# A change to a kernel

A Trainium2 kernel in Tile. Each change is traced through the code before it is run; then its result is given, and at the end why.

## The inputs

From the reference program:

~~~python
D_MODEL = 1024
BATCH = 1
SEQ = 512
DEPTH = 2
CHUNK = 64
Q_BLOCK = 128
N_EVEN = (DEPTH + 1) // 2
N_ODD = DEPTH // 2
DN_ALPHA = (2.0 * DEPTH) ** 0.25
DN_BETA = (8.0 * DEPTH) ** -0.25
LN_EPS = 1e-5
RMS_EPS = 1e-6
GLA_HEADS = 4
GLA_DK = 64
GLA_DV = 128
GLA_GATE_RANK = 16
GLA_TAU = 16.0
GLA_QK = GLA_HEADS * GLA_DK
GLA_V = GLA_HEADS * GLA_DV
GLA_SPLITS = (GLA_QK, GLA_QK, GLA_V, GLA_V, GLA_GATE_RANK)
GLA_IN = sum(GLA_SPLITS)
GLA_OFFSETS = tuple(int(o) for o in np.cumsum(GLA_SPLITS)[:-1])
RW_HEADS = 8
RW_N = 64
RW_W = RW_HEADS * RW_N
RW_DECAY_RANK = 64
RW_A_RANK = 64
RW_GATE_RANK = 160
RW_GN_EPS = 64e-5
RW_SPLITS = (RW_W, RW_W, RW_W, RW_DECAY_RANK, RW_A_RANK, RW_GATE_RANK)
RW_IN = sum(RW_SPLITS)
RW_OFFSETS = tuple(int(o) for o in np.cumsum(RW_SPLITS)[:-1])
EVEN_IN = GLA_IN + RW_IN
EVEN_MIX = GLA_V + RW_W
MLA_HEADS = 16
MLA_NOPE = 64
MLA_ROPE = 32
MLA_V = 64
MLA_Q_RANK = 768
MLA_KV_RANK = 256
MLA_MIX = MLA_HEADS * MLA_V
~~~

The reference program's inputs, by name, type and shape:

~~~text
x: float32 [1, 512, 1024]
positions: int32 [1, 512]
even_w_in: float32 [1, 1024, 3376]
gla_gate_w2: float32 [1, 16, 256]
gla_gate_b: float32 [1, 256]
gla_norm_g: float32 [1, 128]
rwkv_mu: float32 [1, 1824]
rwkv_w0: float32 [1, 512]
rwkv_w2: float32 [1, 64, 512]
rwkv_a0: float32 [1, 512]
rwkv_a2: float32 [1, 64, 512]
rwkv_g2: float32 [1, 160, 512]
rwkv_k_k: float32 [1, 512]
rwkv_k_a: float32 [1, 512]
rwkv_r_k: float32 [1, 8, 64]
rwkv_ln_g: float32 [1, 512]
rwkv_ln_b: float32 [1, 512]
even_w_out: float32 [1, 1024, 1024]
mla_w_in: float32 [1, 1024, 1056]
mla_q_norm_g: float32 [1, 768]
mla_w_q_b: float32 [1, 768, 1536]
mla_kv_norm_g: float32 [1, 256]
mla_w_kv_b: float32 [1, 256, 2048]
mla_w_out: float32 [1, 1024, 1024]
ffn_w_gate_up: float32 [2, 1024, 5632]
ffn_w_down: float32 [2, 2816, 1024]
ln_g: float32 [2, 2, 1024]
ln_b: float32 [2, 2, 1024]
~~~

## The kernel

This version passes the check below. Parts that the changes do not touch are left out, as marked.

~~~python
import math
import numpy as np
import concourse.bass as bass
import concourse.tile as tile
from concourse import mybir
F32 = mybir.dt.float32
F32R = mybir.dt.float32r
I32 = mybir.dt.int32
U32 = mybir.dt.uint32
AF = mybir.ActivationFunctionType
ALU = mybir.AluOpType
AX = mybir.AxisListType
PSUM = bass.MemoryType.PSUM
P = 128
S = 512
D = 1024
NK = D // P
CH = 64
# ... lines 19 to 28 left out
WID = [512, 512, 512, 512, 384, 384]
GROUPS = [(sum(WID[:j]), n) for j, n in enumerate(WID)]
class Cols:
    def __init__(self):
        self.off, self.parts, self.n = {}, [], 0
    def add(self, name, a):
        a = np.asarray(a)
        if a.ndim == 1:
            a = a.reshape(-1, P).T
        assert a.shape[0] == P, (name, a.shape)
        self.off[name] = (self.n, a.shape[1])
        self.parts.append(a)
        self.n += a.shape[1]
    def array(self):
        return np.ascontiguousarray(np.concatenate(self.parts, axis=1).astype(np.float32, copy=False))
def make_consts():
    c = Cols()
    p = np.arange(P)
    c.add("ident", np.eye(P))
# ... lines 48 to 66 left out
    tiles = [list(range(wl, wl + 64)) + list(range(al, al + 64)),
             list(range(gl, gl + 128)),
             list(range(gl + 128, gl + 160)) + list(range(glr, glr + 16))]
# ... lines 70 to 80 left out
def wblocks(w, tiles, width):
    K = w.shape[0]
    out = np.zeros((len(tiles), P, K // P, width), w.dtype)
    for i, cols in enumerate(tiles):
# ... lines 85 to 89 left out
def layout(inp):
    g = {k: np.asarray(v) for k, v in inp.items()}
    A = {}
    x = g["x"][0]
    A["x"] = np.ascontiguousarray(x)
    A["xT"] = np.ascontiguousarray(x.T)
    A["pos"] = np.ascontiguousarray(g["positions"])
    we = g["even_w_in"][0]
    A["w_even"] = wblocks(we, even_cols(), P)
    A["w_eo"] = kblocks(g["even_w_out"][0])
    A["w_mo"] = kblocks(g["mla_w_out"][0])
    rng = lambda a, n=P: list(range(a, a + n))
    for i in range(2):
        gu = g["ffn_w_gate_up"][i]
        for j, (c, n) in enumerate(GROUPS):
            b = np.stack([gu[:, c:c + n], gu[:, HID + c:HID + c + n]], axis=1)
            A[f"w_gu{i}{j}"] = np.ascontiguousarray(b.reshape(NK, P, 2 * n))
        A[f"w_dn{i}"] = kblocks(g["ffn_w_down"][i])
    wi = g["mla_w_in"][0]
    A["w_mi"] = wblocks(wi, [rng(QR), rng(QR + P)] + [rng(P * j) for j in range(6)], P)
    A["w_kpe"] = wblocks(wi, [rng(QR + KVR, 32)], 32)
# ... lines 111 to 113 left out
    A["w_q"] = wblocks(wq, nope + pe, P)
# ... lines 115 to 117 left out
    A["w_k"] = wblocks(wkv, [kn[256 * r:256 * r + 256] for r in range(4)], 256)
    A["w_v"] = np.ascontiguousarray(wkv[:, vv].reshape(2, P, 1024))
    t = np.arange(S)[None, :] // CH - 2 * np.arange(4)[:, None]
    A["bar"] = np.stack([(t == 0) * 1.0, (t == 1) * -1e30]).astype(np.float32)
    A["lng"] = np.ascontiguousarray(g["ln_g"].reshape(4, D))
    A["lnb"] = np.ascontiguousarray(g["ln_b"].reshape(4, D))
# ... lines 124 to 129 left out
    A["w_sm"] = sm
# ... lines 131 to 142 left out
    v.add("lnp", np.full((P, 1), 8 * math.log(2.0), np.float32))
# ... lines 144 to 147 left out
    A["vecs"] = v
    return A
class Ctx:
    @classmethod
    def of(cls, **k):
        c = cls()
        c.__dict__.update(k)
        return c
def gemm3(nc, out, wh, wl, xh, xl, first, last):
    nc.tensor.matmul(out, lhsT=wh, rhs=xh, start=first, stop=False)
    nc.tensor.matmul(out, lhsT=wh, rhs=xl, start=False, stop=False)
    nc.tensor.matmul(out, lhsT=wl, rhs=xh, start=False, stop=last)
def split(nc, h, l, src, eng=None):
    c = nc.scalar.copy(h, src)
    (eng or nc.vector).tensor_tensor(l, in0=src, in1=h, op=ALU.subtract)
    return c
def load_w(g, src, n, pool=None, eng=None):
# ... lines 165 to 167 left out
    nc.sync.dma_start(w[:, :n], src)
    h = pool.tile([P, 1024], F32R, tag="wh", name="wh", bufs=2)
    l = pool.tile([P, 1024], F32R, tag="wl", name="wl", bufs=2)
    split(nc, h[:, :n], l[:, :n], w[:, :n], eng)
    return h, l
def half_w(g, src, tag=None):
    nc = g.nc
    w = g.tp.tile([P, 512], F32, tag="w", name="w", bufs=3)
    h, l = (g.T(tag, n, dt=F32R) if tag else g.tp.tile([P, 512], F32R, tag=n, name=n, bufs=3) for n in ("wh", "wl"))
    nc.sync.dma_start(w, src)
    nc.scalar.copy(h, w)
    nc.gpsimd.tensor_tensor(l, in0=w, in1=h, op=ALU.subtract)
# ... lines 180 to 182 left out
def even_mixer(g, xh, xl, big, big2):
    nc = g.nc
    C, V = g.C, g.V
    tp = g.tp
    def T(tag, name, shape=(P, S), dt=F32):
        n = int(np.prod(shape[1:]))
        t = tp.tile([P, S], dt, tag=tag, name=name, bufs=g.slots[tag])[:, :n]
        if len(shape) == 3:
            t = t.rearrange("p (a b) -> p a b", b=shape[2])
        elif len(shape) == 4:
            t = t.rearrange("p (a b c) -> p a b c", b=shape[2], c=shape[3])
        return t
    def small(tag, shape, bufs=2):
        return tp.tile(list(shape), F32, tag=tag, name=tag, bufs=bufs)
    def ps(tag, n=""):
        return g.pp.tile([P, S], F32, tag=tag, name=f"ps_{tag[0]}{n}", bufs=g.banks[tag])
    g.T, g.small, g.ps = T, small, ps
    g.cb = ['c0', 'c1', 'c2', 'c2']
    def proj(i):
        ws = [half_w(g, g.I["w_even"][i][:, 512 * q:512 * q + 512]) for q in range(2)]
        o = ps("g")
        for k in range(NK):
            h, l = ws[k // 4]
            ks = slice(k % 4 * P, k % 4 * P + P)
            gemm3(nc, o, h[:, ks], l[:, ks], xh[:, k], xl[:, k], k == 0, k == NK - 1)
# ... lines 208 to 213 left out
    g.acc = [big[:, 3072:3584], big[:, 3584:4096]]
# ... lines 215 to 217 left out
    def load_x(k):
        t = T("S0", "xt")
        nc.sync.dma_start(t, g.I["xT"][k * P:(k + 1) * P, :])
        split(nc, xh[:, k], xl[:, k], t)
    def load_first(j, half):
        w, h, l = T("L", "fw"), T("S1", "fwh", dt=F32R), T("S2", "fwl", dt=F32R)
        nc.sync.dma_start(w, g.I["w_even"][j][:, half * 512:half * 512 + 512])
        split(nc, h, l, w)
        fw[j, half] = h, l
    first = [ps("g"), ps("g"), ps("c0")]
    for half in range(2):
# ... lines 229 to 232 left out
        for k in range(4 * half, 4 * half + 4):
            for j in range(3):
                h, l = fw[j, half]
                ks = slice(k % 4 * P, k % 4 * P + P)
                gemm3(nc, first[j], h[:, ks], l[:, ks], xh[:, k], xl[:, k], k == 0, k == NK - 1)
    g.load_consts()
    nc.sync.dma_start(wsm, g.I["w_sm"])
# ... lines 240 to 245 left out
    shift(first[0], *mu("mu_wa"), wa)
    nc.scalar.activation(wa[:64], wa[:64], AF.Tanh)
    g.sg = big2[:, 0, :S]
    shift(first[1], *mu("mu_g"), g.sg)
    nc.scalar.activation(g.sg, g.sg, AF.Sigmoid)
    o = first[2]
    g.sg2 = big2[:, 0, S:]
    nc.scalar.copy(g.sg2[32:48], o[32:48])
# ... lines 254 to 273 left out
    st = [Ctx() for i in range(4)]
    g.slow = 2.5
    def rproj(i):
        e = st[i]
        e.sw, e.av = sw[i], av[i]
        e.kT, e.rT, e.vT = T(f"S{i % 3}", "kT"), T(f"S{i % 3}", "rT"), T("E", "vT")
        for j, (t, n) in enumerate(((e.kT, "mu_k"), (e.rT, "mu_r"), (e.vT, "mu_v"))):
# ... lines 281 to 288 left out
    def gemms():
        yield 0
        for o in "0 1 2 k 3 v g".split():
# ... lines 292 to 320 left out
    def w_out():
        while not {"proj", "o0", "o1"} <= done:
            yield 1
        w = g.I["w_eo"]
        acc = [ps(t) for t in ("g", "g", "c1", "c1")]
        def part(t, k, wt, first, last):
            ts_ = slice(t * P, t * P + P)
            gemm3(nc, acc[t], xh[:, k, ts_], xl[:, k, ts_], *wt, k == first, k == last)
        def half(n, kb, tag=None):
            return [half_w(g, w[n, kb][:, 512 * q:512 * q + 512], tag) for q in range(2)]
        for kb in (2, 3, 0, 1):
            ws = half(0, kb)
            for q in range(2):
                k = 2 * kb + q
                while (f"o{k - 4}" if k > 3 else "oa") not in done:
                    yield 1
                split(nc, xh[:, k], xl[:, k], st[k - 4].out if k > 3 else g.oa[k])
# ... lines 338 to 341 left out
        nc.scalar.dma_start(x, g.I["x"].rearrange("(t p) d -> p t d", p=P))
        bs = g.cp.tile([P, 4, 2, 6], F32, tag="bs", name="bs", bufs=2)
        for t in range(4):
            residual(nc, x[:, t], acc[t], bs[:, t], 0)
        acc = [ps(t) for t in ("c0", "c0", "c2", "l")]
        norm = Norm(g, 0, x, bs)
        ws = {2 * kb + q: w for kb in (2, 3, 0, 1) for q, w in enumerate(half(1, kb, "S1" if kb > 1 else "S2"))}
        for t in range(4):
            for k in (4, 5, 6, 7, 0, 1, 2, 3):
                part(t, k, ws[k], 4, 3)
            residual(nc, x[:, t], acc[t], bs[:, t], 1)
            norm.scale(t)
            if t < 2:
                norm.turn(t, "g")
# ... lines 356 to 362 left out
def behind(g, ins, first):
    g.tc.add_manual_dep(ins.ins, first.ins.name, mybir.DependencyInfo(mybir.DependencyClass.NoSync, mybir.DependencyReason.DATA),
# ... lines 365 to 370 left out
    at = [0.0] * len(streams)
    mult = [1, 0.9, 0.7, 0.8, 1.5, 0.7, 1.6, 1]
    live = set(range(len(streams)))
# ... lines 374 to 388 left out
def rwkv_prep(g, e, i):
    nc = g.nc
    C, V, T, ps = g.C, g.V, g.T, g.ps
# ... lines 392 to 395 left out
    nc.vector.tensor_tensor(Wm, in0=cs, in1=e.sw, op=ALU.subtract)
# ... lines 397 to 406 left out
    nc.tensor.matmul(pss, lhsT=C("ones64"), rhs=sq, start=True, stop=True)
# ... lines 408 to 412 left out
    e.AR = AR = g.tp.tile([P, 2, S], F32, tag="AR", name="AR", bufs=2)
# ... lines 414 to 425 left out
    def tr(src):
        o = ps(g.cb[i], i)
        for j in range(4):
            nc.tensor.transpose(out=o[:, j * P:(j + 1) * P], in_=src[:, j * P:(j + 1) * P], identity=C("ident"))
        return o
    M = {}
    for src, n in ((Bt, "b"), (Kt, "k")):
        ma, mr = T(f"S{i % 3}", "Ma" + n, (P, 8, CH)), T(f"S{i % 3}", "Mr" + n, (P, 8, CH))
        def masked(h, ov):
            nc.vector.tensor_tensor(ma[:, 4 * h:4 * h + 4], in0=ov[:, :, 0], in1=bc(C("mS")[:, :CH].unsqueeze(1), [P, 4, CH]), op=ALU.mult)
            nc.vector.tensor_tensor(mr[:, 4 * h:4 * h + 4], in0=ov[:, :, 1], in1=bc(C("mS")[:, CH:].unsqueeze(1), [P, 4, CH]), op=ALU.mult)
        o = {}
        for hh in halves(g, i):
            o.update((h, ps(g.cb[i], i)) for h in hh)
            for c in range(NCH):
                for h in hh:
                    hs, cs_ = slice(64 * h, 64 * h + 64), slice(64 * (c % 2), 64 * (c % 2) + 64)
                    nc.tensor.matmul(o[h][cs_, (c // 2) * P:(c // 2 + 1) * P], lhsT=src[hs, c * CH:(c + 1) * CH],
# ... lines 444 to 447 left out
        if n == "b":
            tm = ss.rearrange("p (u t) -> p u t", t=CH)
            nc.vector.tensor_tensor(tm, in0=ma, in1=bc(C("m16").unsqueeze(1), [P, 8, CH]), op=ALU.mult)
# ... lines 451 to 462 left out
    nc.vector.tensor_tensor(e.Vt.rearrange("p (u v) -> p u v", v=CH), in0=ov, in1=bc(mn.unsqueeze(2), [P, 8, CH]), op=ALU.subtract)
    nc.scalar.copy(e.Btt, tr(Bt))
    nc.scalar.copy(e.Ktt, tr(Kt))
# ... lines 466 to 469 left out
    nc.tensor.matmul(pb, lhsT=C("ones64"), rhs=bq, start=True, stop=True)
# ... lines 471 to 480 left out
    for h in range(2):
        nc.scalar.copy(e.AM[h][:, :, 1, :], o.rearrange("p (h j v) -> p h j v", h=2, v=CH)[:, h])
    yield 2
def halves(g, i):
    return ((0, 1),) if g.banks[g.cb[i]] > 1 else ((0,), (1,))
# ... lines 486 to 489 left out
def bounce_in(g, src, dst):
    nc = g.nc
    d = g.dp.tile([8, 16, 8, 16], F32, tag="di", name="di", bufs=2)
    nc.sync.dma_start(d.rearrange("q r u t -> (q r) (u t)"), src.rearrange("p u t -> p (u t)"))
    for q in range(8):
        nc.sync.dma_start(dst[8 * q:8 * q + 8], d[q].transpose([1, 0, 2]))
def bounce_out(g, src, dst):
    nc = g.nc
    d = g.dp.tile([8, 8, 16, 16], F32, tag="do", name="do", bufs=4)
    nc.sync.dma_start(d.rearrange("q u r t -> (q u) (r t)"), src.rearrange("p r t -> p (r t)"))
    for q in range(8):
        nc.sync.dma_start(dst[16 * q:16 * q + 16], d[q].transpose([1, 0, 2]))
def rwkv_chunks(g, e, i):
    nc = g.nc
    C, T, ps, small, M = g.C, g.T, g.ps, g.small, e.M
# ... lines 505 to 520 left out
    m16 = bc(C("m16").rearrange("p (b t) -> p b t", t=16).unsqueeze(1), [P, 8, 4, 16])
    for d, s in ((D, Dc), (Dt, Dct)):
        nc.vector.tensor_tensor(d.rearrange("p u (b t) -> p u b t", t=16), in0=bc(s.unsqueeze(2), [P, 8, 4, 16]), in1=m16, op=ALU.mult)
    def off(nm):
        nc.vector.tensor_tensor(No, in0=M["ab"], in1=bc(C(nm).unsqueeze(1), [P, 8, CH]), op=ALU.mult)
# ... lines 526 to 532 left out
    nc.scalar.copy(W, prod(No, D))
# ... lines 534 to 539 left out
    nc.scalar.copy(W, prod(No, D))
# ... lines 541 to 544 left out
    for h in range(2):
# ... lines 546 to 551 left out
        nc.scalar.copy(x.rearrange("p j a n -> p (j a n)"), o)
# ... lines 553 to 574 left out
    def state_finish(par, ov, sel):
        nc.vector.tensor_tensor(sel(GT), in0=ov[:, :, 0, :], in1=bc(C("eye64").unsqueeze(1), [P, 4, CH]), op=ALU.add)
# ... lines 577 to 582 left out
    def out_finish(par, ov, sel):
        nc.vector.tensor_tensor(sel(RR), in0=ov[:, :, 0, :],
                                in1=e.R.rearrange("p (j q n) -> p j q n", q=2, n=CH)[:, :, par, :], op=ALU.add)
        nc.scalar.copy(sel(e.Y), ov[:, :, 1, :])
# ... lines 587 to 606 left out
def rwkv_out(g, e, i):
    nc = g.nc
    C, V, T, ps = g.C, g.V, g.T, g.ps
# ... lines 610 to 613 left out
    nc.tensor.matmul(pv, lhsT=C("ones64"), rhs=sq, start=True, stop=True)
# ... lines 615 to 635 left out
def gla_begin(g, pz):
    nc = g.nc
    V, T = g.V, g.T
    L = [Ctx(), Ctx()]
    for i, e in enumerate(L):
# ... lines 641 to 645 left out
        nc.vector.scalar_tensor_tensor(z, in0=z, scalar=0.0, in1=m, op0=ALU.min, op1=ALU.subtract)
# ... lines 647 to 651 left out
def gla_projections(g, L, proj, done):
    nc = g.nc
    T = g.T
    g.v, g.gate = [], []
    def keys():
        for i, e in enumerate(L):
# ... lines 658 to 660 left out
            nc.scalar.copy(e.k, proj(16 + 2 * i))
            yield 5 * g.slow
        done.add("gk")
    def plain(dst, c, name):
        for i in range(4):
            t = T("L" if name == "gv" else "S1", name)
            nc.scalar.copy(t, proj(c + i))
# ... lines 668 to 671 left out
def gla_scores(g, L):
    nc = g.nc
    C, T, ps = g.C, g.T, g.ps
    acc = [a.rearrange("p (c t) -> p c t", t=CH) for a in g.acc]
    for a in acc:
        nc.gpsimd.memset(a, 0.0)
    for n, m in enumerate((0, 32, 16, 8, 4, 2, 1)):
        msk = bc((C("eye64") if m == 0 else C(f"lv{m}")).unsqueeze(1), [P, NCH, CH]).bitcast(U32)
        for i, e in enumerate(L):
            if m == 0:
                ql, kl = e.q, e.k
            else:
# ... lines 684 to 688 left out
                nc.vector.tensor_tensor(dd[:, :, 1], in0=b3[:, :, 1], in1=ref, op=ALU.subtract)
                nc.vector.tensor_tensor(dd[:, :, 0], in0=ref, in1=b3[:, :, 0], op=ALU.subtract)
# ... lines 691 to 700 left out
            nc.vector.copy_predicated(cols(acc[i]), cols(msk), cols(o.rearrange("p (c t) -> p c t", t=CH)))
            yield 2.5
def gla_states(g, L):
    nc = g.nc
    C, T, ps = g.C, g.T, g.ps
# ... lines 706 to 708 left out
    def turn(h, o, i, one):
        if h:
            nc.tensor.transpose(out=o, in_=i, identity=one)
        else:
            nc.tensor.matmul(o, lhsT=i, rhs=one, start=True, stop=True)
    for i, e in enumerate(L):
        ke = T("v", "ke")
        nc.vector.tensor_tensor(ch(ke), in0=bc(ch(e.b)[:, :, CH - 1:CH], [P, NCH, CH]), in1=ch(e.b), op=ALU.subtract)
# ... lines 717 to 719 left out
        for c in range(NCH):
            for h in range(2):
                turn(h, p[hs[1 - h], c * CH:(c + 1) * CH], ke[hs[h], c * CH:(c + 1) * CH], C("ident")[hs[h], hs[h]])
        kt = T("v", "kt", (P, NCH, CH))
        nc.scalar.copy(kt.rearrange("p c t -> p (c t)"), p)
# ... lines 725 to 727 left out
        for r in range(2):
            p = ps("l")
            for j in range(4):
                for h in range(2):
                    turn(h, p[hs[1 - h], j * P:(j + 1) * P], g.v[2 * i + h][:, (4 * r + j) * CH:(4 * r + j + 1) * CH], C("ident"))
            for h in range(2):
                (nc.vector.tensor_copy if h else nc.scalar.copy)(SV[h][r][hs[1 - h]], p[hs[1 - h]].rearrange("p (c v) -> p c v", v=P))
            yield 3
        for r in range(2):
# ... lines 737 to 740 left out
            for c in range(4 * r, min(4 * r + 4, NCH - 1)):
                for h in range(2):
                    st, nx, kv = SV[h][r][hs[h], c % 4], SV[h][(c + 1) // 4][hs[h], (c + 1) % 4], o[hs[h], c % 4 * P:c % 4 * P + P]
                    if c == 0:
                        nc.gpsimd.memset(st, 0.0)
                        nc.scalar.copy(nx, kv)
# ... lines 747 to 751 left out
        for h in range(2):
# ... lines 753 to 755 left out
            nc.gpsimd.tensor_copy(qa[hs[1 - h]].rearrange("p c t -> p (c t)"), g.acc[i][hs[1 - h]])
        yield 2
def gla_silu(g):
    table(g, "natural_log_exp_and_others", [g.nc.scalar.activation(t, t, AF.Silu) for t in g.gate])
def gla_out(g, L):
    nc = g.nc
    C, V, T, ps = g.C, g.V, g.T, g.ps
# ... lines 763 to 765 left out
    for j in range(4):
# ... lines 767 to 773 left out
        nc.scalar.copy(o, p)
# ... lines 775 to 777 left out
    g.oa = [T("L", "go") for hd in range(4)]
    nc.vector.tensor_scalar(ms[:, 0], in0=ms[:, 0], scalar1=1.0 / 128, scalar2=RMS_EPS, op0=ALU.mult, op1=ALU.add)
    rsqrt(g, ms[:, 1], ms[:, 0], ms[:, 2])
    for j in range(4):
        on = out[j]
        nc.vector.tensor_tensor(hv(on), in0=hv(on), in1=bc(ms[:, 1, j].unsqueeze(2), [P, 4, P]), op=ALU.mult)
        pt = ps("c2" if j % 2 else "l")
        for hd in range(4):
            nc.tensor.transpose(out=pt[:, hd * P:(hd + 1) * P], in_=on[:, hd * P:(hd + 1) * P], identity=C("ident"))
        ts_ = slice(j * P, j * P + P)
        for hd in range(4):
            nc.vector.scalar_tensor_tensor(g.oa[hd][:, ts_], in0=pt[:, hd * P:(hd + 1) * P], scalar=V("gla_g"), in1=g.gate[hd][:, ts_],
                                           op0=ALU.mult, op1=ALU.mult)
        yield 3
# ... lines 792 to 798 stand in the diff
    def step(self, ns):
        if self.gen is None:
            return
        self.credit += ns
        while self.credit > 0:
            try:
                self.credit -= next(self.gen)
            except StopIteration as e:
                self.gen, self.result = None, e.value
                return
    def finish(self):
        self.step(1e12)
        return self.result
def residual(nc, x, p, bs, n):
# ... lines 813 to 815 left out
class Norm:
    def __init__(self, g, li, xt, bs, final=None):
        self.g, self.xt, self.bs, self.final = g, xt, bs, final
        self.gb = g.cp.tile([P, 2, D], F32, tag="gb", name="gb")
        g.nc.sync.dma_start(self.gb[:, 0], g.I["lng"][li].partition_broadcast(P))
        g.nc.sync.dma_start(self.gb[:, 1], g.I["lnb"][li].partition_broadcast(P))
    def scale(self, t):
# ... lines 823 to 829 left out
        for c in cols:
            y = self.xt[:, t, c]
            nc.vector.scalar_tensor_tensor(y, in0=y, scalar=mv[:, 0:1], in1=gb[:, 0, c], op0=ALU.subtract, op1=ALU.mult)
        nc.vector.reciprocal(rs, rs)
        for c in cols:
            y = self.xt[:, t, c]
            nc.vector.scalar_tensor_tensor(y, in0=y, scalar=rs, in1=gb[:, 1, c], op0=ALU.mult, op1=ALU.add)
            if self.final is not None:
                nc.sync.dma_start(self.final[t * P:(t + 1) * P, c], y)
    def turn(self, t, tag="s"):
        g, nc = self.g, self.g.nc
        for q in range(2):
            p = g.pp.tile([P, S], F32, tag=tag, name="ps_s", bufs=2)
            for j in range(4):
# ... lines 844 to 855 stand in the diff
    norm = Norm(g, li, xt, bs, final)
    for n in range(2):
        acc = [g.pp.tile([P, S], F32, tag="g", name="ps_g", bufs=4) for t in range(4)]
        def part(t, kb, a, hl):
            for q, (h, l) in enumerate(hl):
                k = 2 * kb + q
                ts_ = slice(t * P, t * P + P)
                gemm3(nc, acc[t], a[q][0][:, ts_], a[q][1][:, ts_], h, l, k == 0, k == nk - 1)
        def halves(h, l):
            return [(h[:, :512], l[:, :512]), (h[:, 512:], l[:, 512:])]
        nl = late if n else 2
        for kb in range(nb - nl):
            hl = halves(*load_w(g, w[n, kb], 1024))
            a = rows(n, kb)
            for t in range(4):
                part(t, kb, a, hl)
                yield 1300, 2 * kb + 1
        hls, as_ = [], []
        for i in range(nl):
            kb = nb - nl + i
            as_.append(rows(n, kb))
            if n == 0:
                hls.append(halves(*load_w(g, w[n, kb], 1024)))
                continue
            r = g.wp.tile([P, 1024], F32, tag="w", name="w", bufs=2)
            nc.sync.dma_start(r, w[n, kb])
            hls.append(park(i))
            for q, (h, l) in enumerate(hls[i]):
                split(nc, h, l, r[:, 512 * q:512 * q + 512])
        for t in range(4):
            for i in range(nl):
                part(t, nb - nl + i, as_[i], hls[i])
# ... lines 888 to 893 stand in the diff
def run(gen):
    while True:
        try:
            next(gen)
        except StopIteration as e:
            return e.value
class Hidden:
    def __init__(self, pool):
        self.pool, self.tiles = pool, {}
    def make(self, i, name="hid", dt=F32):
        return self.pool.tile([P, GROUPS[i][1] // P, S], dt, tag=f"hid{i}", name=name)
    def tile(self, i):
        if i not in self.tiles:
            self.tiles[i] = self.make(i)
        return self.tiles[i]
    def row(self, k):
        i = next(i for i, (c, n) in enumerate(GROUPS) if k < (c + n) // P)
        return self.tile(i)[:, k - GROUPS[i][0] // P]
    def park(self, i):
        t = self.make(i, "park", F32R)
        return [(t[:, 2 * q], t[:, 2 * q + 1]) for q in range(2)]
def ffn(g, i, hid, ep):
    nc = g.nc
    tp = g.tp
    xh, xl = g.xh, g.xl
    def E(name):
        return ep.tile([P, S], F32, tag="e", name=name, bufs=10)
    Sh, Sl = (tp.tile([P, 3, 4, 256], F32R, name=n) for n in ("Sh", "Sl"))
    def place(t, S_, name):
# ... lines 923 to 947 stand in the diff
        count[0] += 1
        if spare and count[0] % 3 == 0:
            if not third:
                third.extend(hid.make(4 + r, "third", F32R).rearrange("p m s -> p (m s)") for r in range(2))
            hl = third
        else:
            hl = [g.wp.tile([P, 1024], F32R, tag=t, name=t, bufs=2) for t in ("wh", "wl")]
# ... lines 955 to 965 stand in the diff
                    for u in range(2):
                        for a in range(2 - b):
                            nc.tensor.matmul(acc[u][:, :n], lhsT=A_[a][:, k, P * u:P * u + P], rhs=w[:, q], start=first and k + a + b == 0,
                                             stop=k + b == 4, skip_group_check=True)
    def blocks(j):
# ... lines 971 to 978 stand in the diff
                b = [t[:, 0:2], t[:, 2:4]]
            for k in range(4):
                nc.sync.dma_start(b[k // 2][:, k % 2], w[4 * r + k][:, q * n:q * n + n])
            out[r, q] = b
        return out, load
    def group(j):
        c, n = GROUPS[j]
# ... lines 986 to 993 stand in the diff
                return {"P1": B11, "P2": B21, "P3": B22}[name]
            if name == "P6":
# ... lines 996 to 1003 stand in the diff
            if name == "P7":
                sub(B12, B22, B12)
                return B12
            sub(T2[k2], B21, T2[k2])
            return T2[k2]
        def add(name, u, x, o=None):
# ... lines 1010 to 1037 stand in the diff
                    d.w = add(name, u, d.u)
                elif name == "P7":
# ... lines 1040 to 1046 stand in the diff
                    nc.vector.tensor_tensor(d.v, in0=d.v, in1=d.u, op=ALU.mult)
        def turn(half):
            for u in range(2):
                y = (e[u].w, e[u].v)[half]
                t = 2 * half + u
                p = g.pp.tile([P, S], F32, tag="s", name="ps_s", bufs=2)[:, :n]
                for m in range(n // P):
# ... lines 1054 to 1080 stand in the diff
            x.step("P7", more)
# ... lines 1082 to 1088 stand in the diff
    sc = g.tp.tile([P, S], F32, tag="rope", name="rope")
    n = [0]
    def t():
        n[0] += 1
        return sc[:, n[0] * CH - CH:n[0] * CH]
    def ts(o, a, s1, op0, s2=None, op1=None):
        nc.gpsimd.tensor_scalar(o, in0=a, scalar1=s1, scalar2=s2, op0=op0, **({"op1": op1} if op1 is not None else {}))
    def tt(o, a, b, op):
        nc.gpsimd.tensor_tensor(o, in0=a, in1=b, op=op)
    def rnd(o, a, e):
        M = float(1.5 * 2.0 ** (23 + e))
        ts(o, a, M, ALU.add)
        ts(o, o, -M, ALU.add)
    r, pn, w, T, lo = t(), t(), t(), t(), t()
    ts(r, g.pos, g.C("freq"), ALU.mult)
    from fractions import Fraction
    inv2pi = Fraction(1, 2) / Fraction(31415926535897932384626433832795028841971693993751058209749445923, 10 ** 64)
    first = True
    for e in (19, 7, -5):
        yield 1
        rnd(pn, r, e)
        tt(r, r, pn, ALU.subtract)
# ... lines 1111 to 1117 left out
        for cc, frac in ((c1, True), (c2, False)):
# ... lines 1119 to 1122 left out
            if first:
# ... lines 1124 to 1127 left out
            tt(T, T, w, ALU.subtract)
            if first:
                ts(lo, pn, float(c3), ALU.mult)
            first = False
# ... lines 1132 to 1140 left out
    for ph in (0.25, 0.0):
        yield 1
        a = t()
        if ph:
            ts(a, T, ph, ALU.add)
            rnd(w, a, 0)
            tt(a, a, w, ALU.subtract)
# ... lines 1148 to 1151 left out
        tt(a, a, w, ALU.subtract)
        turns.append(a)
    tabs = []
    for b in turns:
        yield 4
        a = g.tp.tile([P, S], F32, tag="sin", name="sin", bufs=2)[:, :CH]
# ... lines 1158 to 1163 left out
def mla(g, xh, xl, tabs, x):
    nc = g.nc
    C, V = g.C, g.V
    tp = g.tp
    def T(tag, n=S, dt=F32):
        return tp.tile([P, S], dt, tag="t", name=tag, bufs=g.nt)[:, :n]
    def ps(tag, n=""):
        return g.pp.tile([P, S], F32, tag=tag, name=f"ps_{tag[0]}{n}", bufs={"g": 4, "s": 2, "t": 1, "o": 1}[tag])
    def fm(src, K, ah, al, n=P):
        h, l = load_w(g, src, K * n)
# ... lines 1174 to 1180 left out
    def rope(p, n, outs):
# ... lines 1182 to 1185 left out
        for i, o in enumerate(outs):
            rs = slice(32 * i, 32 * i + 32)
            nc.vector.tensor_tensor(o, in0=a[rs], in1=b[rs], op=ALU.add)
    cos, sin = (tp.tile([P, S], F32, name=n) for n in ("cos", "sin"))
    for o, d in zip((cos, sin), tabs):
        for q in range(4):
            nc.sync.dma_start(o[32 * q:32 * q + 32], bc(d.unsqueeze(1), [16, 2, S]))
    nc.gpsimd.tensor_scalar(sin, in0=sin, scalar1=C("sgn"), scalar2=None, op0=ALU.mult)
    Vv = tp.tile([P, 4, 1024], F32, tag="Vv", name="Vv")
    ones = tp.tile([P, P], F32, name="ones")
    nc.gpsimd.memset(ones, 1.0)
    def first():
        ws = []
        for j in range(4):
            if j < 2:
                h, l = load_w(g, g.I["w_mi"][j], 1024, None, nc.gpsimd)
# ... lines 1202 to 1204 left out
            nc.sync.dma_start(w, g.I["w_mi"][j])
            ws.append([(T("wh", dt=F32R), T("wl", dt=F32R)) for q in range(2)])
            for q, (h, l) in enumerate(ws[j]):
                split(nc, h, l, w[:, 512 * q:512 * q + 512], nc.gpsimd)
        o = [ps("g") for j in range(4)]
        for half in range(2):
            ts_ = slice(half * 256, half * 256 + 256)
            for j in range(4):
                for k in range(NK):
                    h, l = ws[j][k // 4]
                    ks = slice(k % 4 * P, k % 4 * P + P)
                    gemm3(nc, o[j][:, ts_], h[:, ks], l[:, ks], xh[:, k, ts_], xl[:, k, ts_], k == 0, k == NK - 1)
        return o
    def compress(i, n, gname, o):
        hs, ls, sq = [], [], T("csq")
        for j in range(n):
            p = o[j] if j < len(o) else fm(g.I["w_mi"][i + j], NK, X(xh), X(xl))
# ... lines 1222 to 1224 left out
            nc.vector.scalar_tensor_tensor(l, in0=p, scalar=V(gname, j), in1=h, op0=ALU.mult, op1=ALU.subtract)
# ... lines 1226 to 1230 left out
    def token_rstd(sq, width, scale):
# ... lines 1232 to 1234 left out
        r = tp.tile([P, 8], F32, tag="rstd", name="rstd", bufs=2)
# ... lines 1236 to 1241 left out
    o = first()
    kh, kl, ksq = compress(0, 2, "kv_g", o[:2])
    p = fm(g.I["w_kpe"][0], NK, X(xh), X(xl), 32)
# ... lines 1245 to 1255 left out
    def token_values():
        wv = [load_w(g, g.I["w_v"][k], 1024) for k in range(2)]
# ... lines 1258 to 1265 left out
    def queries_keys():
        for r in range(4):
            if r == 1:
                yield from token_values()
            Q = tp.tile([100, 4, S], F32, tag="Q", name="Q", bufs=2)
            K = tp.tile([100, 4, S], F32, tag="K", name="K", bufs=2)
            nc.sync.dma_start(Q[96:100], bc(g.I["bar"][0].unsqueeze(1), [4, 4, S]))
            nc.sync.dma_start(K[96:100], bc(g.I["bar"][1].unsqueeze(1), [4, 4, S]))
            nc.gpsimd.tensor_copy(K[64:96], bc(kpe[64:96].unsqueeze(1), [32, 4, S]))
            h, l = load_w(g, g.I["w_k"][r], 512)
# ... lines 1276 to 1284 left out
            for j in (8 + r, 2 * r, 2 * r + 1):
                h, l = load_w(g, g.I["w_q"][j], 6 * P)
# ... lines 1287 to 1291 left out
                if j < 8:
                    nc.scalar.copy(Q[0:64, 2 * (j % 2)], p[0:64])
                    nc.scalar.copy(Q[0:64, 2 * (j % 2) + 1], p[64:128])
# ... lines 1295 to 1298 left out
    mh, ml = xh, xl
    PT, pr = {}, {}
    def scores(h, qb):
        nk = (qb + 1) * P
        Q, K = QK[h // 4]
        p = ps("s")
        nc.tensor.matmul(p[:, :nk], lhsT=Q[:, h % 4, qb * P:(qb + 1) * P], rhs=K[:, h % 4, :nk], start=True, stop=True)
        mx = tp.tile([P, 4], F32, tag="mx", name="mx", bufs=8)
        nc.vector.tensor_reduce(mx[:, 0:1], in_=p[:, :nk], axis=AX.X, op=ALU.max)
        sc = qs[:, 2 * qb:2 * qb + 1]
        nc.vector.tensor_scalar(mx[:, 1:2], in0=mx[:, 0:1], scalar1=sc, scalar2=-1.0, op0=ALU.mult, op1=ALU.mult)
        e = pr[h, qb] = T("pr", nk)
        nc.scalar.activation(e, p[:, :nk], AF.Exp, bias=mx[:, 1:2], scale=sc, accum_out=mx[:, 2:3])
        nc.vector.reciprocal(mx[:, 3:4], mx[:, 2:3])
        nc.vector.tensor_scalar(e, in0=e, scalar1=mx[:, 3:4], scalar2=None, op0=ALU.mult)
    def turn(h, qb):
        if qb == 0:
            PT[h] = [T("PT") for kb in range(4)]
        pt = ps("t")
        e = pr.pop((h, qb))
        for kb in range(qb + 1):
            nc.tensor.transpose(out=pt[:, kb * P:(kb + 1) * P], in_=e[:, kb * P:(kb + 1) * P], identity=C("ident"))
        for kb in range(qb + 1):
            (nc.scalar.copy if kb % 2 else nc.vector.tensor_copy)(PT[h][kb][:, qb * P:(qb + 1) * P], pt[:, kb * P:(kb + 1) * P])
    def values(h):
        hp, e = h // 2, h % 2
        if e == 0:
            return
        o = ps("o")
        t = [PT.pop(h - 1), PT.pop(h)]
        for kb in range(4):
            for e in range(2):
                nc.tensor.matmul(o[64 * e:64 * e + 64, kb * P:], lhsT=Vv[:, kb, (h - 1 + e) * 64:(h + e) * 64], rhs=t[e][kb][:, kb * P:],
                                 start=kb == 0, stop=kb == 3)
        split(nc, mh[:, hp], ml[:, hp], o)
        if g.dbg:
            d = T("dbg")
            nc.vector.tensor_copy(d, o)
            nc.sync.dma_start(g.O["om"][hp], d)
    qk = queries_keys()
# ... lines 1339 to 1345 stand in the diff
            yield ns
            if k >= 3:
                return
    dn = None
    units = [(h, qb) for h in range(16) for qb in range(4)]
    LAG = 2
    for n in range(len(units) + LAG + 1):
        if n < len(units):
            h, qb = units[n]
            if qb == 0 and h % 4 == 0:
                while len(QK) <= h // 4:
                    qk.step(1000)
            scores(h, qb)
        if 0 <= n - LAG < len(units):
            turn(*units[n - LAG])
        if n - LAG - 1 >= 0 and units[n - LAG - 1][1] == 3:
            values(units[n - LAG - 1][0])
        if n >= 48 and dn is None:
            dn = Background(downs())
        (dn or qk).step(1800 if n < 6 else 1000)
    dn.finish()
    return down
def body(tc, I, O, coff, voff, dbg=False):
    nc = tc.nc
    g = Ctx()
    g.table = None
    g.nc, g.tc, g.I, g.O, g.dbg = nc, tc, I, O, dbg
    from contextlib import ExitStack
    with ExitStack() as es:
        cp = g.cp = es.enter_context(tc.tile_pool(name="cp", reuse_waits="tile", bufs=1))
        g.dp = es.enter_context(tc.tile_pool(name="dp", bufs=1, space=bass.MemoryType.DRAM))
        cst = cp.tile([P, I["cst"].shape[1]], F32, name="cst")
        vec = cp.tile([P, I["vec"].shape[1]], F32, name="vec")
        def load_consts():
            nc.sync.dma_start(vec, I["vec"])
            nc.sync.dma_start(cst, I["cst"])
            pi = cp.tile([P, CH], I32, name="pi")
            for b in range(8):
                nc.sync.dma_start(pi[16 * b:16 * b + 16], I["pos"][0, b * CH:(b + 1) * CH].partition_broadcast(16))
# ... lines 1385 to 1387 left out
        g.C = lambda n: cst[:, coff[n][0]:coff[n][0] + coff[n][1]]
        g.V = lambda n, i=0: vec[:, voff[n][0] + i:voff[n][0] + i + 1]
        g.vec, g.voff = vec, voff
        xh = g.xh = cp.tile([P, NK, S], F32R, name="xh")
        xl = g.xl = cp.tile([P, NK, S], F32R, name="xl")
        big = cp.tile([P, 4 * D], F32, tag="x", name="big")
        big2 = cp.tile([P, 2, D], F32, tag="gb", name="big2")
        g.slots = {"E": 4, "S0": 14, "S1": 14, "S2": 14, "L": 8, "v": 2}
        g.banks = dict(g=2, c0=2, c1=2, c2=1, l=1)
        g.sink = None
        with tc.tile_pool(name="tp0", reuse_waits="tile", bufs=1) as tp, tc.tile_pool(name="ps_tp0", bufs=1, space=PSUM) as g.pp:
            g.tp = tp
# ... lines 1400 to 1404 left out
        g.wp = es.enter_context(tc.tile_pool(name="wp", reuse_waits="tile", bufs=1))
        g.pp = es.enter_context(tc.tile_pool(name="pp", reuse_waits="tile", bufs=1, space=PSUM))
        def down(hid, i, li, left, beside=None, **kw):
            late = 4
            S_ = g.tp.tile([P, 4 * late, S], F32R, name="late")
            def rows(n, kb):
                if beside:
                    beside.step(1)
                if n == 0 and kb == 2:
                    for f in left:
                        f()
                i_ = kb - (NH // 2 - late)
                if n and i_ >= 0:
                    hl = [(S_[:, 4 * i_ + q], S_[:, 4 * i_ + 2 + q]) for q in range(2)]
                else:
                    h, l = (g.tp.tile([P, 1024], F32R, tag=t, name=t, bufs=2) for t in ("ah", "al"))
                    hl = [(h[:, 512 * q:512 * q + 512], l[:, 512 * q:512 * q + 512]) for q in range(2)]
                for q in range(2):
                    g.copied = split(nc, *hl[q], hid.row(2 * kb + q))
                return hl
            run(down_ln(g, I[f"w_dn{i}"], NH, rows, x, li, late=late, park=hid.park, **kw))
# ... lines 1426 to 1437 stand in the diff
                tabs = rope.finish()
            dump("x1")
        g.nt = 30
        with tc.tile_pool(name="tp2", reuse_waits="tile", bufs=1) as tp:
            g.tp = tp
            down2 = mla(g, xh, xl, tabs, x)
# ... lines 1444 to 1458 stand in the diff
    import concourse.bacc as bacc
    from concourse.bass_utils import run_bass_kernel_spmd
    arrays = layout(inputs)
    vecs, consts = arrays.pop("vecs"), make_consts()
    arrays["vec"], arrays["cst"] = vecs.array(), consts.array()
    nc = bacc.Bacc("TRN2", target_bir_lowering=False, num_devices=1)
    I = {k: nc.dram_tensor("in_" + k, a.shape, mybir.dt.from_np(a.dtype), kind="ExternalInput").ap() for k, a in arrays.items()}
    out = nc.dram_tensor("out_x", (S, D), F32, kind="ExternalOutput").ap()
    with tile.TileContext(nc) as tc:
        body(tc, I, {"out": out}, consts.off, vecs.off)
    r = run_bass_kernel_spmd(nc, [{"in_" + k: a for k, a in arrays.items()}], core_ids=[0])
    return r.results[0]["out_x"].reshape(1, S, D)
~~~

## The check

Each version is built for the chip and then run in the instruction-level simulator with its race detector on. The run must end, and the outputs must be finite and agree with the reference within bounds. A version can fail by a data race, a semaphore race, a deadlock, NaN or inf, wrong values, a read of memory that it has not written, or a refusal by the build. The simulator fills memory that was never written with NaN and refuses most reads of bytes that still belong to an earlier tile. Tile gives a tile its slot at its first write; tiles of one tag take their slots in the order in which the code first writes them, while other ready work may be reordered; a deadlock over slots is found when the kernel is built.

## Change 1, to the kernel above

~~~diff
--- before.py
+++ after.py
@@ -792,7 +792,6 @@
     if g.dbg:
         for hd in range(4):
             nc.sync.dma_start(g.O["oa"][hd], g.oa[hd])
-LOW = ("PD", "DD", "DD"), ("PP", "PP", "PP")
 class Background:
     def __init__(self, gen):
         self.gen, self.credit, self.result = gen, 0.0, None
@@ -844,12 +843,11 @@
                 k = 4 * q + j
                 nc.tensor.transpose(out=p[:, j * P:(j + 1) * P], in_=self.xt[:, t, k * P:(k + 1) * P], identity=g.C("ident"))
             p = p.rearrange("p (j t) -> p j t", t=P)
-            if g.sink and t > 1:
-                g.sink(t, q, p)
+            if g.sink and g.sink(t, q, p):
                 continue
             sl = (slice(None), slice(4 * q, 4 * q + 4), slice(t * P, t * P + P))
             split(nc, g.xh[sl], g.xl[sl], p)
-def down_ln(g, w, nk, rows, xt, li, final=None, late=4, park=None):
+def down_ln(g, w, nk, rows, xt, li, final=None, late=4, park=None, between=None):
     nc = g.nc
     nb = nk // 2
     bs = g.cp.tile([P, 4, 2, 6], F32, tag="bs", name="bs", bufs=2)
@@ -888,6 +886,8 @@
             residual(nc, xt[:, t], acc[t], bs[:, t], n)
             if n:
                 norm.scale(t)
+                if between and t == 3:
+                    between()
                 if final is None:
                     norm.turn(t)
             yield 2600, nk
@@ -923,25 +923,42 @@
         return {"P1": t[:, :4, :256], "P2": t[:, 4:, :256], "P4": t[:, 4:, 256:], "P7": t[:, :4, 256:],
                 "P5": S_[:, 0], "P6": S_[:, 1], "P3": S_[:, 2]}[name]
     A = {n: (place(xh, Sh, n), place(xl, Sl, n)) for n in ("P1", "P2", "P3", "P4", "P5", "P6", "P7")}
-    full = [{n: hid.row(8 + 4 * u + i).rearrange("p (k t) -> p k t", t=P) for i, n in enumerate(("P1", "P2", "P7", "P6"))} for u in range(2)]
+    full = {}
+    def whole(u):
+        if u not in full:
+            full[u] = {n: hid.row(12 + 4 * u + i).rearrange("p (k t) -> p k t", t=P)
+                       for i, n in enumerate(("P1", "P2", "P7", "P6"))}
+        return full[u]
+    def keep(u, q, p):
+        nc.scalar.copy(whole(u)["P2" if q else "P1"], p)
+    def again(x):
+        for u in range(2):
+            for q in range(2):
+                p = g.pp.tile([P, S], F32, tag="s", name="ps_s", bufs=2)
+                for i in range(4):
+                    k = 4 * q + i
+                    nc.tensor.transpose(out=p[:, i * P:(i + 1) * P], in_=x[:, u, k * P:(k + 1) * P], identity=g.C("ident"))
+                keep(u, q, p.rearrange("p (j t) -> p j t", t=P))
     def sink(t, q, p):
+        if t < 2:
+            keep(t, q, p)
+            return False
         u = t % 2
-        f = full[u]
-        def out(n, src, eng=None):
-            split(nc, *(A[n][r][:, :, P * u:P * u + P] for r in range(2)), src, eng)
-        n = "P2" if q else "P1"
-        nc.gpsimd.tensor_tensor(f[n], in0=A[n][0][:, :, P * u:P * u + P], in1=A[n][1][:, :, P * u:P * u + P], op=ALU.add)
+        f = whole(u)
+        def out(n, src):
+            split(nc, *(A[n][r][:, :, P * u:P * u + P] for r in range(2)), src)
         if q == 0:
             nc.vector.tensor_tensor(f["P7"], in0=f["P1"], in1=p, op=ALU.subtract)
         else:
             nc.vector.tensor_tensor(f["P6"], in0=p, in1=f["P7"], op=ALU.subtract)
+            out("P4", p)
             out("P6", f["P6"])
             nc.vector.tensor_tensor(f["P1"], in0=f["P6"], in1=f["P1"], op=ALU.add)
             out("P5", f["P1"])
-            out("P7", f["P7"], nc.gpsimd)
+            out("P7", f["P7"])
             nc.vector.tensor_tensor(f["P2"], in0=f["P2"], in1=f["P6"], op=ALU.subtract)
             out("P3", f["P2"])
-            out("P4", p)
+        return True
     third = []
     count = [0]
     def parts(n, spare):
@@ -955,11 +972,11 @@
         return [x[:, :2 * n].rearrange("p (q n) -> p q n", q=2) for x in hl]
     def banks(chain):
         return [g.pp.tile([P, S], F32, tag=t, name="ps_g", bufs=4 if t == "g" else 1) for t in ("to" if chain else "gg")]
-    def product(name, n, source, acc, first=True, spare=True, eng="DD"):
+    def product(name, n, source, acc, first=True, spare=True):
         A_ = A[name]
         for k2 in range(2):
             h, l = parts(n, spare)
-            split(nc, h, l, source(k2), nc.gpsimd if eng[k2] == "P" else nc.vector)
+            split(nc, h, l, source(k2))
             for b, w in enumerate((h, l)):
                 for q in range(2):
                     k = 2 * k2 + q
@@ -971,8 +988,10 @@
         c, n = GROUPS[j]
         w = g.I[f"w_gu{i}{j}"]
         out = {}
-        def load(r, q):
-            if (r, q) == (0, 0) and j != 1:
+        def load(r, q, early=False):
+            if early:
+                b = [hid.tile(0)[:, 2 * k2:2 * k2 + 2] for k2 in range(2)]
+            elif (r, q) == (0, 0) and j != 1:
                 b = [g.wp.tile([P, 1024], F32, tag="w", name="w", bufs=2)[:, :2 * n].rearrange("p (k n) -> p k n", k=2) for k2 in range(2)]
             else:
                 t = tp.tile([P, 2048], F32, tag="raw", name="raw", bufs=4)[:, :4 * n].rearrange("p (k n) -> p k n", k=4)
@@ -986,8 +1005,10 @@
         B, load = blocks(j)
         e = [Ctx(), Ctx()]
         acc, T2 = {}, []
-        def sub(o, a, b):
-            nc.gpsimd.tensor_tensor(o, in0=a, in1=b, op=ALU.subtract)
+        def sub(o, a, b, eng=nc.gpsimd):
+            eng.tensor_tensor(o, in0=a, in1=b, op=ALU.subtract)
+        def row(name, u, i):
+            return (hid.row(4 + 2 * i + u) if j == 1 else E(name))[:, :n]
         def source(name, k2):
             B11, B12, B21, B22 = (B[r, q][k2] if (r, q) in B else None for r in range(2) for q in range(2))
             if name in ("P1", "P2", "P3"):
@@ -996,8 +1017,9 @@
                 if not T2:
                     tt = g.cp.tile([P, 2, D], F32, tag="gb", name="tt").rearrange("p a b -> p (a b)")
                     T2.extend(tt[:, 2 * k * n:2 * k * n + 2 * n].rearrange("p (k n) -> p k n", k=2) for k in range(2))
-                sub(B11, B12, B11)
-                sub(T2[k2], B22, B11)
+                eng = nc.gpsimd if j else nc.vector
+                sub(B11, B12, B11, eng)
+                sub(T2[k2], B22, B11, eng)
                 return T2[k2]
             if name == "P5":
                 return B11
@@ -1010,28 +1032,18 @@
             o = E(name)[:, :n] if o is None else o
             nc.vector.tensor_tensor(o, in0=acc[name][u][:, :n], in1=x, op=ALU.add)
             return o
-        def step(name, spare=True, eng="DD"):
+        def step(name, spare=True):
             chained = {"P2": "P1", "P4": "P7"}.get(name)
-            if chained in acc:
-                acc[name] = acc[chained]
-            else:
-                acc[name] = banks(name in ("P1", "P2") and not (j == 1 and name == "P1"))
-                chained = None
-            product(name, n, lambda k2: source(name, k2), acc[name], chained is None, spare, eng)
+            acc[name] = acc[chained] if chained else banks(name == "P1" and j != 1)
+            product(name, n, lambda k2: source(name, k2), acc[name], chained is None, spare)
             for u in range(2):
                 d = e[u]
                 if name == "P1":
-                    d.s1 = E("s1")[:, :n]
+                    d.s1 = row("s1", u, 0)
                     nc.scalar.copy(d.s1, acc[name][u][:, :n])
-                    if j == 1:
-                        acc.pop("P1", None) if u else None
                 elif name == "P2":
-                    if chained:
-                        d.g = E("g")[:, :n]
-                        nc.scalar.activation(d.g, acc[name][u][:, :n], AF.Silu)
-                    else:
-                        d.g = add(name, u, d.s1)
-                        nc.scalar.activation(d.g, d.g, AF.Silu)
+                    d.g = row("g", u, 1)
+                    nc.scalar.activation(d.g, acc[name][u][:, :n], AF.Silu)
                 elif name == "P6":
                     d.u = add(name, u, d.s1)
                 elif name == "P5":
@@ -1040,7 +1052,7 @@
                     d.v = add(name, u, d.w)
                 elif name == "P3":
                     add(name, u, d.w, d.w)
-                    nc.gpsimd.tensor_tensor(d.w, in0=d.w, in1=d.g, op=ALU.mult)
+                    nc.vector.tensor_tensor(d.w, in0=d.w, in1=d.g, op=ALU.mult)
                 else:
                     add(name, u, d.u, d.u)
                     nc.scalar.activation(d.u, d.u, AF.Silu)
@@ -1054,27 +1066,35 @@
                     nc.tensor.transpose(out=p[:, m * P:(m + 1) * P], in_=y[:, m * P:(m + 1) * P], identity=g.C("ident"))
                 nc.scalar.copy(hid.tile(j)[:, :, t * P:(t + 1) * P], p.rearrange("p (m t) -> p m t", t=P))
         return Ctx.of(load=load, step=step, turn=turn)
-    def work():
-        gs = [group(j) for j in range(len(GROUPS))]
-        for r, q in ((0, 0), (1, 0), (0, 1), (1, 1)):
+    gs = [group(j) for j in range(len(GROUPS))]
+    def load():
+        for r, q in ((0, 0), (1, 0)):
             gs[0].load(r, q)
         gs[1].load(0, 0)
+        for r, q in ((0, 1), (1, 1)):
+            gs[0].load(r, q)
+    def begin():
+        gs[0].step("P1", False)
+    def work():
+        gs[1].load(1, 0, True)
+        gs[1].step("P1", False)
+        gs[0].step("P2", False)
+        gs[1].step("P2", False)
         last = len(gs) - 1
         for j, x in enumerate(gs):
             more = j < 4
-            if j != 1:
-                x.step("P1", more and j > 0, LOW[i][0] if j == 0 else "DD")
-            if j == 0:
-                gs[1].step("P1", False, LOW[i][1])
-            else:
+            if j:
+                if j > 1:
+                    x.step("P1", more)
+                gs[j - 1].step("P4", more)
                 gs[j - 1].turn(0)
-                gs[j - 1].step("P4", more)
                 for r, q in ((1, 0), (0, 1), (1, 1)):
                     x.load(r, q)
-            x.step("P2", more and j > 0, LOW[i][2] if j == 0 else "DD")
+                if j > 1:
+                    x.step("P2", more)
+            x.step("P6", more)
             if j:
                 gs[j - 1].turn(1)
-            x.step("P6", more)
             x.step("P5", more)
             if 0 < j < last:
                 gs[j + 1].load(0, 0)
@@ -1082,7 +1102,7 @@
             x.step("P3", more)
         gs[last].step("P4", False)
         return [lambda h=h: gs[last].turn(h) for h in range(2)]
-    return sink, work
+    return Ctx.of(sink=sink, again=again, load=load, begin=begin, work=work)
 def rope_tables(g):
     nc = g.nc
     tp = g.cp
@@ -1339,7 +1359,7 @@
     while not QK:
         next(qk)
     qk = Background(qk)
-    down = down_ln(g, g.I["w_mo"], NK, lambda n, kb: [(mh[:, k], ml[:, k]) for k in (2 * kb, 2 * kb + 1)], x, 2, park=lambda i: g.park(i))
+    down = down_ln(g, g.I["w_mo"], NK, lambda n, kb: [(mh[:, k], ml[:, k]) for k in (2 * kb, 2 * kb + 1)], x, 2, park=lambda i: g.park(i), between=lambda: g.between())
     ahead = [0]
     def downs():
         for ns, k in down:
@@ -1426,12 +1446,16 @@
         with tc.tile_pool(name="tp1", reuse_waits="tile", bufs=1) as tp:
             hid = Hidden(tp)
             with tc.tile_pool(name="tu1", reuse_waits="tile", bufs=1) as g.tp:
-                g.sink, work = ffn(g, 0, hid, tp)
+                f = ffn(g, 0, hid, tp)
+                f.load()
+                f.again(x)
+                f.begin()
+                g.sink = f.sink
                 for t in (2, 3):
                     g.norm.turn(t)
                 g.sink = None
                 dump("x0")
-                left = work()
+                left = f.work()
             with tc.tile_pool(name="td1", reuse_waits="tile", bufs=1) as g.tp:
                 rope = Background(rope_tables(g))
                 down(hid, 0, 1, left, rope)
@@ -1444,15 +1468,18 @@
         with tc.tile_pool(name="tp3", reuse_waits="tile", bufs=1) as tp:
             hid = Hidden(tp)
             with tc.tile_pool(name="tu3", reuse_waits="tile", bufs=1) as g.tp:
-                g.sink, work = ffn(g, 1, hid, tp)
+                f = ffn(g, 1, hid, tp)
+                g.sink = f.sink
                 def places(i):
                     if i:
                         return hid.park(i - 1)
                     return [tuple(tp.tile([P, S], F32R, tag="e", name="park", bufs=10) for r in range(2)) for q in range(2)]
                 g.park = places
+                g.between = lambda: (f.load(), f.begin())
                 run(down2)
+                g.sink = None
                 dump("x2")
-                left = work()
+                left = f.work()
             with tc.tile_pool(name="td3", reuse_waits="tile", bufs=1) as g.tp:
                 down(hid, 1, 3, left, final=O["out"])
 def kernel(**inputs):
~~~

### Trace

1. Hunks in order.
- `LOW` goes; `turn` now asks `g.sink(t, q, p)` for every t and skips the split only on a true return.
- `down_ln` gains `between`, called in pass n=1 after `norm.scale(3)`.
- `full` becomes lazy `whole(u)` on `hid.row(12 + 4 * u + i)` (was `8 + 4 * u + i`). `keep` and `again` are new, writing P1/P2 rows from PSUM tag "s". `sink` keeps t<2 and reorders its splits.
- `product`/`step` lose `eng`. `load` gains `early`, using `hid.tile(0)`.
- `sub` gains an engine; `row` puts group 1's s1 and g in `hid.row(4 + 2 * i + u)`; `step` chains P2 on P1 always.
- `work` is split into `load`, `begin`, `work`; step order changes; `ffn` returns a Ctx.
- `mla` passes `between`; `body` calls the new functions for both FFNs.

2. Return value of `sink`. For t<2 it returns False, so `turn` goes on to `split(nc, g.xh[sl], g.xl[sl], p)`. For t>=2 it returns True. A `None` sink short-circuits. In the first FFN only t = 2, 3 are turned under the sink, and `again(x)` supplies `keep` for u = 0, 1. Every P1/P2 row read by `sink` for u=0 (t=2) and u=1 (t=3) is therefore written first.

3. Operands of `keep`. `nc.scalar.copy` reads PSUM and writes fp32 SBUF, shape [128, 4, 128] from `p.rearrange("p (j t) -> p j t", t=P)`, and the row view is [128, 4, 128]. ScalarE may read PSUM. `again` holds tag "s" with bufs=2, the same as `turn`. This is legal.

4. Order inside `sink`. `out("P4", p)` moved before P6; it only reads p and writes `t[:, 4:, 256:]`. P7 is P1−p; P6 is p−P7; P1 becomes P6+P1; P2 becomes P2−P6. `out("P7", f["P7"])` follows the last change to P7, and `f["P1"]` is replaced only after P7 has read it. Values match the old order.

5. Which hid tiles does `whole` touch? `WID = [512, 512, 512, 512, 384, 384]`, so cumulative rows are 4, 8, 12, 16, 19, 22. `whole(0)` takes rows 12 to 15: tile 3, rows 0 to 3. `whole(1)` takes rows 16, 17, 18 (tile 4, all three rows) and row 19 (tile 5, row 0). All indices are in range, and the old rows 8 to 15 were tiles 2 and 3 only. So `hid.tile(4)` and `hid.tile(5)` are now created at this point and, by `if i not in self.tiles`, kept in `Hidden.tiles`.

6. Who else uses tags "hid4" and "hid5"? `third.extend(hid.make(4 + r, "third", F32R)...)` calls `make` directly, which requests `tag=f"hid{i}"` from the same pool `tp1`/`tp3`, opened with `bufs=1`. Each tag has one slot. Question: is the "hid" tile of tag hid4 finished before "third" wants the slot?

7. When `third` is first written. `count[0]` rises once per k2, so twice per `product`. Before the loop: group 0 P1 (1, 2), group 1 P1 (3, 4), group 0 P2 (5, 6), group 1 P2 (7, 8), all with `spare` False. In the loop j=0, `more` is True, and no P1 or P2 runs; `x.step("P6", more)` draws count 9 at k2=0. `spare and count[0] % 3 == 0` holds, `third` is empty, so it is made and `split(nc, h, l, source(k2))` writes it: h in the hid4 slot, l in hid5.

8. When the earlier tile ends. `hid.tile(4)` was first written by `keep(1, ...)`, before step 7's split. Later `gs[j - 1].turn(0)` and `turn(1)` at j=5 execute `nc.scalar.copy(hid.tile(j)[:, :, t * P:(t + 1) * P], ...)` for group 4, on the same memoized tile object. `down` then reads it through `hid.row(2 * kb + q)`. Tile releases a tile only after all its accessors, so the slot of hid4 is not free until group 4's turns and the down projection have run. Likewise hid5, whose last writes are the `left` turns of group 5.

9. Is that a cycle, or could group 4 run first? The P6 product of group 0 needs h and l in `third` before its k2=0 matmuls. Its `acc` comes from `banks(False)`, tag "gg" with bufs=4, two tiles per call. P5, P7 and later groups also take "gg" tiles, first written in code order, each waiting for older ones to be released. The P6 accumulators are released only after `add("u", ...)` reads them, which follows the matmuls on `third`. Group 4's accumulators come many allocations later on that tag, so group 4's turn cannot run before group 0's P6. Hence: `third` waits for hid.tile(4)'s release, that waits for group 4's turn, which waits for P6, which waits for `third`. The cycle closes, in the first FFN and again in the second.

10. Could the old code have had this? Before, `full` used tiles 2 and 3, so "third" was the first tile of tags hid4 and hid5, with `spare` off from j=4, and `hid.tile(4)` was created only at j=5, after third's last use. The order was one-way there; the row shift reverses it.

11. Other places, briefly. The early load uses `hid.tile(0)[:, 2 * k2:2 * k2 + 2]`, [128, 2, 512], with n=512, and its readers (group 1 P2) precede `gs[0].turn(0)` at j=1 on the same tile object; plain write-after-read. It is reloaded into "raw" by `x.load(1, 0)` at j=1, before P7 reads B21, so P7 sees the same data.

12. Group 1's s1 and g occupy rows 4 to 7 (tile 1), replacing E tiles. Their last readers (P6, and P3's multiply with g for half 0, P4's for half 1) come before or at the `step("P4")` of j=2; `gs[1].turn(0)` now follows that P4, so tile 1 is overwritten only after it. This explains the swap of `turn(0)` and `step("P4")`.

13. PSUM for the chained P1s: group 0 P1 takes tags "t" and "o", group 1 P1 takes two "gg" tiles; both are held through their P2. Two further "gg" tiles remain, and the steps in between allocate none. In the second FFN, `places(1..3)` takes hid0 to hid2 as park tiles, all accessed before `down2` ends; `hid.tile(0)` is first written afterwards, at `f.work()`. `whole` avoids hid2 for that reason.

14. Weighing: the one finding is certain on every schedule, because bufs=1 and group 4's turn, a later accessor of `hid.tile(4)`, cannot run before group 0's P6, which needs `third` (step 9). It arises before any numeric result exists, as the slot allocation at build time finds no way to place "third". The expected outcome is a deadlock reported in the build, at tags hid4/hid5 in the first FFN.

Verdict before the run: it deadlocks (chance of passing: 4 in 100).

### Result

The version deadlocked.

~~~text
DeadlockException: Deadlock detected!
Tile raw_4669 (needed by I-4670, InstDMACopy from kernel.py::1000) is waiting for a slot of tag 'raw' (without tag= or offset=, a tile's tag is its name) of pool 'tu1' (bufs=4); all of that tag's slots are held by raw_4219, raw_4224, raw_4229, raw_4234.
Tile third_4466 (needed by I-4471, InstTensorCopy from kernel.py::161) is waiting for a slot of tag 'hid4' of pool 'tp1' (bufs=1); all of that tag's slots are held by hid_4257.
Tile wh_4545 (needed by I-4548, InstTensorCopy from kernel.py::161) is waiting for a slot of tag 'wh' (without tag= or offset=, a tile's tag is its name) of pool 'wp' (bufs=2); all of that tag's slots are held by wh_4485, wh_4509.
Tile w_4776 (needed by I-4779, InstDMACopy from kernel.py::1000) is waiting for a slot of tag 'w' (without tag= or offset=, a tile's tag is its name) of pool 'wp' (bufs=2); all of that tag's slots are held by w_4214, w_4775.
If the tiles on a line above must be live at the same time, raise bufs= for their tag or give some of them another tag.
  line 1494, in kernel: with tile.TileContext(nc) as tc:
~~~

## Why change 1 failed

Another version passed the same check. Against the failing version (the hunks that bear on the fault; 3 others are left out):

~~~diff
--- before.py
+++ after.py
@@ -926,8 +926,9 @@
     full = {}
     def whole(u):
         if u not in full:
-            full[u] = {n: hid.row(12 + 4 * u + i).rearrange("p (k t) -> p k t", t=P)
-                       for i, n in enumerate(("P1", "P2", "P7", "P6"))}
+            t = [hid.make(i, "full") for i in ((4, 5) if u else (3,))]
+            rows = [t[i // 3][:, i % 3] if u else t[0][:, i] for i in range(4)]
+            full[u] = {n: r.rearrange("p (k t) -> p k t", t=P) for n, r in zip(("P1", "P2", "P7", "P6"), rows)}
         return full[u]
     def keep(u, q, p):
         nc.scalar.copy(whole(u)["P2" if q else "P1"], p)
~~~

The message's root line is `third_4466`, waiting for the only slot of tag `hid4`, held by `hid_4257`.

`whole(1)` takes rows 16 to 19 through `hid.row`. With tiles ending at rows 4, 8, 12, 16, 19 and 22, that is all of tile 4 and row 0 of tile 5. `hid.row` memoizes, so `keep` (tile 4) and `sink` (tile 5, the P6 row) first write the same tile objects that the turns of groups 4 and 5 and the down projection use later. They stay live until then.

`third` asks for tags `hid4` and `hid5` through `hid.make`. `count[0]` is 8 after four products, so `x.step("P6", more)` of group 0 makes it 9 and needs `third`. Group 4's turn comes only after that product, and the ring closes. The waits of `raw_4669`, `wh_4545` and `w_4776` follow: their holders are likely all tied up behind the stuck P6.

The rule comes from code and message: with `bufs=1`, one slot per tag, freed only when its tile's last access is done.

In the repair, `hid.make(i, "full")` creates separate tiles whose accesses end with `sink`. The slot then passes from full to `third` to the hidden tile. That cures the fault. The kernel before the change used rows 8 to 15, tiles 2 and 3, so `third` was first in `hid4` and `hid5`.

On a chip. The build stops while the instructions are being ordered, so no program exists and nothing reaches a chip.

The trace in hindsight. The forecast was right, by the right cause. Steps 5 to 9 decided it: row arithmetic, the one-slot tag, count 9 at P6 and the memoized tile.

False words: steps 9 and 13 say `tag "gg"` and `two "gg" tiles`; iterating the string `"gg"` gives tag `g` twice, with bufs=4. Step 12 says `P4's for half 1` reads g; P4 multiplies `d.v` by `d.u`, and only P3 reads `d.g`. P3 precedes both `turn(0)` and that P4 in either order, so step 12's explanation of their swap falls too. Step 11 says that P7 reads B21; in `source`, P7 reads B12 and B22, and it is P4 that reads B21 after the reload. Step 9's `add("u", ...)` is `add(name, u, d.s1)` in the code.

Step 13's reason why `whole` avoids hid2 is a guess. The second FFN's deadlock in step 9 is not run: the message names `tp1`, `tu1` and the shared `wp`, and neither `tp3` nor `tu3`. The result settles that `hid4` is where the ring closes. No second fault was named.

To carry over. When a change moves scratch rows into tiles that are memoized and live to the end, list every other tile of the same tag with bufs=1 and check that no access of the earlier one waits for the later one's first write, as group 4's turn here waits for P6 and so for `third`.
